# A change to a kernel

A Trainium2 kernel in raw Bass. Each change is traced through the code before it is run; then its result is given, and at the end why.

## The inputs

From the reference program:

~~~python
D_MODEL = 1024
BATCH = 1
SEQ = 1024
DEPTH = 2
GRID_W = 64
CTX_LEN = 256
CHUNK = 128
A_HEADS = 4
A_HEAD_DIM = 128
A_W = A_HEADS * A_HEAD_DIM
B_GROUPS = 4
B_GROUP_DIM = 128
B_W = B_GROUPS * B_GROUP_DIM
AB_IN = 3 * A_W + 2 * B_W
AB_OUT = A_W + B_W
C_HEADS = 16
C_KV_HEADS = 4
C_GROUP = C_HEADS // C_KV_HEADS
C_HEAD_DIM = 64
C_Q_W = C_HEADS * C_HEAD_DIM
C_KV_W = C_KV_HEADS * C_HEAD_DIM
C_IN = 2 * C_Q_W + 2 * C_KV_W
WINDOW = 128
Q_BLOCK = 128
ROPE_BASE = 10000.0
NORM_EPS = 1e-6
NEG_INF = -1e30
N_EVEN = (DEPTH + 1) // 2
N_ODD = DEPTH // 2
DEPTH_2 = 1
D_MIX = D_MODEL
ATTN_WIDTH = D_MIX // 2
HEAD_DIM = 64
N_HEADS = ATTN_WIDTH // HEAD_DIM
CONV_WIDTH = D_MIX - ATTN_WIDTH
CONV_GROUPS = CONV_WIDTH // HEAD_DIM
CONV_K = 31
D_IN = 3 * ATTN_WIDTH + N_HEADS + 2 * CONV_WIDTH
D_FF = int(math.ceil((8 * D_MODEL / 3) / 256) * 256)
N_MOD = 6
EPS = 1e-6
_drawn_inputs = setup_inputs
def setup_inputs(seed=0):
    out = dict(first_inputs(seed))
    for name, value in second_inputs(seed + 1).items():
        if name != "x":
            out[name + "_2"] = value
    return out
def setup_inputs(seed=0):
    import zlib
    import numpy as np
    out = dict(_drawn_inputs(seed))
    spreads = {}
    factors = {'ctx': 4.029,
     'norm_g': 7.674,
     'ada_b': 2.875,
     'v_norm_g': 8.0,
     'spatial_b': 8.0,
     'sink_logit': 8.0,
     'final_g': 2.745,
     'conv_b_2': 40.727,
     'conv_ln_g_2': 16.024,
     'conv_ln_b_2': 64.0,
     'mix_pre_g_2': 3.199,
     'mix_post_g_2': 10.475,
     'ffn_pre_g_2': 3.107,
     'ffn_post_g_2': 12.303,
     'ada_b_2': 3.614}
    for name, (base, spread) in spreads.items():
        noise = np.random.default_rng([zlib.crc32(name.encode()), seed]).standard_normal(out[name].shape)
        drawn = base * np.exp(spread * noise) if base else spread * noise
        out[name] = __import__('jax').numpy.asarray(drawn.astype(out[name].dtype))
    for name, factor in factors.items():
        out[name] = (out[name] * factor).astype(out[name].dtype)
    return out
~~~

## The kernel

This version passes the check below. Parts that the changes do not touch are left out, as marked.

~~~python
import math
from contextlib import ExitStack
import numpy as np
import concourse.bass as bass
from concourse import mybir
F32 = mybir.dt.float32
F32R = mybir.dt.float32r
ALU = mybir.AluOpType
ACT = mybir.ActivationFunctionType
AX = mybir.AxisListType
P = 128
D = 1024
KT = D // P
T = 1024
C = 256
HALF = 512
# ... lines 17 to 33 left out
WSLOTS, RSLOTS = 8, 4
# ... lines 35 to 44 left out
def shape_tables():
# ... lines 46 to 59 left out
    chan = np.concatenate([np.cos(ang), np.sin(ang)], axis=1)
# ... lines 61 to 76 left out
def plan():
# ... lines 78 to 81 left out
    def lin(name, layer, group, part, ws, kts=KT, kind="lin", mid=None, last=False, h="H", **kw):
        tl.append(dict(kind=kind, name=name, layer=layer, group=group, part=part, ws=ws, kts=kts,
                       mid=mid, last=last, h=h, **kw))
    def weights(layer, group, ks=range(KT)):
        return [slot("split", (layer, group, k), None) for k in ks]
    def ev(kind, name, **kw):
        tl.append(dict(kind=kind, name=name, **kw))
    def ada_beside(*vs):
        return [(v, k, x, slot("raw", ("ada", v, k, x), None)) for v in vs for k in range(KT) for x in range(2)]
    def adav(v, n):
        ws = [slot("raw", ("ada", v, k, n), None) for k in range(KT)]
        ev("adav", ("adav", v, n), v=v, n=n, ws=ws)
    ev("params", "params")
    for k in range(KT):
# ... lines 96 to 117 stand in the diff
    lin(("u", "h0"), "ab", "u", "h0", w, last=True, mid=("stat", 0, "c"), midk=6)
    ev("apply", ("apply", 0, "c"), n=0, part="c")
    w = weights("ab", "xb")
    adav(2, 0)
    lin(("xb", "h1"), "ab", "xb", "h1", w, last=True)
# ... lines 123 to 125 left out
    lin(("u", "h1"), "ab", "u", "h1", w, mid=("adac", 2, 0))
# ... lines 127 to 205 left out
    for g in range(2):
# ... lines 207 to 211 left out
        for p in x2:
# ... lines 213 to 217 left out
            early = {(0, "h0"): 6, (0, "h1"): 7}.get((g, p))
# ... lines 219 to 226 left out
    ev("attc", "attc", ada=adas)
    ev("hload", ("hload", 1, "h0"), n=1, part="h0")
# ... lines 229 to 231 left out
    for p in x2:
        for g in (0, 1):
            w = weights("co", g) if (g, p) != (0, "h0") else w_co
            if (g, p) == (0, "h1"):
                ev("statpost", ("statpost", 2, "h0"), n=2, part="h0")
                normed2("h0", 0, range(0, 3))
# ... lines 238 to 247 stand in the diff
    for name, p in (("cv", "h0"), ("cg", "h0"), ("cv", "h1"), ("cg", "h1")):
        if (name, p) == ("cv", "h1"):
# ... lines 250 to 284 left out
    def stats(n, p, mid=False):
# ... lines 286 to 306 left out
    def hidden(ch, p, w, last=True, **kw):
        lin(("fi", ch, p), "fi", ch, p, w, last=last, **kw)
    def hidden_out(ch, p, w, last=True, gs=(0, 1)):
# ... lines 310 to 356 left out
def program(nc, a, marks, old):
    TL, SLOTS = plan()
    ctx = ExitStack()
    with ctx:
        slab = ctx.enter_context(nc.sbuf_tensor("slab", [P, 212000 // 4], F32))
        base = [None]
        def at(name, shape, dt, off):
            return nc.alloc_sbuf_tensor_at(name, [P] + shape, dt, offset=BASE + off)
        BASE = 16512
        HREG, WREG, XREG = 0, 81920, 122880
        MREG = 163840
        HXH, HXL = at("HXH", [KT, T], F32R, HREG), at("HXL", [KT, T], F32R, HREG + 32768)
        HCH, HCL = at("HCH", [KT, C], F32R, HREG + 65536), at("HCL", [KT, C], F32R, HREG + 73728)
        AHH, AHL = at("AHH", [2, T], F32R, HREG + 65536), at("AHL", [2, T], F32R, HREG + 73728)
# ... lines 371 to 376 stand in the diff
        o = [MREG + 32768]
        def small(name, shape, dt=F32):
# ... lines 379 to 382 left out
        TM = [small(f"TM{i}", [HALF]) for i in range(3)]
        SUM, RST = small("SUM", [HALF]), small("RST", [HALF])
        ACCP = [at(f"ACCP{x}", [HALF], F32, MREG + 2048 * x) for x in range(4)]
        ACC = [at(f"ACC{x}", [HALF], F32, MREG + 8192 + 2048 * x) for x in range(2)]
        ACC7 = [at(f"ACC7{x}", [HALF], F32, MREG + 16384 + 2048 * x) for x in range(2)]
# ... lines 388 to 393 left out
        IDF, IDR, ONF = small("IDF", [P]), small("IDR", [P], F32R), small("ONF", [P])
# ... lines 395 to 398 left out
        CS = small("CS", [KT, 4])
# ... lines 400 to 403 left out
        M = MREG
# ... lines 405 to 408 left out
        SBB = at("SBB", [4, P], F32, M + 28672)
        CHH, CHL = at("CHH", [256], F32R, M + 30720), at("CHL", [256], F32R, M + 31744)
        SWRAW = at("SWRAW", [4, P], F32, M + 16384)
        CHRAW = at("CHRAW", [256], F32, M + 18432)
# ... lines 413 to 447 left out
        SUM3 = at("SUM3", [HALF], F32, HREG + 65536)
        SUM2 = {p: at(f"SUM2{p}", [HALF], F32, HREG + 65536 + 2048 * i) for i, p in enumerate(("h0", "h1"))}
# ... lines 450 to 455 left out
        PS = ctx.enter_context(nc.psum_tensor("PS", [P, 8, HALF], F32))
# ... lines 457 to 468 left out
        def did(semaphore, *names, by=1):
            counts[semaphore.name] = counts.get(semaphore.name, 0) + by
            for n in names:
                marks[n] = (semaphore, counts[semaphore.name])
        def so_far(semaphore):
            return counts[semaphore.name]
        def upto(*name):
            return of(*name)[1]
        def of(*name):
            name = name[0] if len(name) == 1 else name
            if not old:
                return products_done, 1
            s, v = old[name]
            return semaphores[s.name], v
        semaphores = {}
        def sem(name):
            semaphores[name] = ctx.enter_context(nc.semaphore(name))
            return semaphores[name]
# ... lines 487 to 492 stand in the diff
        stage_free = [sem(f"stage_free{r}") for r in range(3)]
        h_loaded = [sem(f"h_loaded{k}") for k in range(4)]
        rows_back = [sem(f"rows_back{k}") for k in range(4)]
        split_stored = [sem(f"split_stored{j}") for j in range(4)]
        qk_loaded, v_loaded = ([sem(f"{n}{b}") for b in range(2)] for n in ("qk_loaded", "v_loaded"))
        masks_loaded = sem("masks_loaded")
        v_low_stored = [sem(f"v_low_stored{j}") for j in range(4)]
        q_stored = [sem(f"q_stored{j}") for j in range(4)]
        ab_loaded = [sem(f"ab_loaded{i}") for i in range(6)]
        rq_loaded, g_loaded, ot_stored, nb_loaded = (
            [sem(f"{n}{b}") for b in range(2)]
# ... lines 504 to 508 left out
                IN_HOME.setdefault(HOME[e["name"]], []).extend((e["name"], i) for i in range(len(e.get("ks", range(KT)))))
# ... lines 510 to 517 stand in the diff
                return len(e["ks"]) * (2 if k == "sum" and e["n"] == 2 else 1)
            if k in ("sum",):
# ... lines 520 to 522 left out
            if k == "spat":
                return 4
            if k == "kv":
                return 2 if e["part"] == "c" else 4
            if k == "tok" and l == "ab":
# ... lines 528 to 540 left out
        def tm_before(name, i):
            if name in HOME:
                ring = IN_HOME[HOME[name]]
                n = ring.index((name, i))
                return [ring[n - 3]] if n >= 3 else []
            n = TMAT[(name, i)]
            return [TMID[n - 3]] if n >= 3 else []
        def tm(name, i, w=HALF, p0=0, p1=P):
            if name in HOME:
                return bank(HOME[name], 1 + IN_HOME[HOME[name]].index((name, i)) % 3, w, p0, p1)
            return TM[TMAT[(name, i)] % 3][p0:p1, 0:w]
# ... lines 552 to 558 stand in the diff
            return (RST0[part] if n == 0 else RST2[part] if n == 2 else RST)[:, 0:w]
        def tcount(z, which):
# ... lines 561 to 576 left out
        TB = {w: {x: n for n, x in enumerate(TILES[w])} for w in "cf"}
# ... lines 578 to 588 left out
        splits = [n for n, x in enumerate(SLOTS) if x[0] == "split" and x[1][:2] != ("b2", "f")]
        WPOS = {n: i % WSLOTS for i, n in enumerate(splits)}
# ... lines 591 to 597 stand in the diff
                    order.append((e["mid"], e))
            if e["kind"] in ("attc", "attf") or (e["kind"] == "conv" and e["i"] == -3):
# ... lines 600 to 602 left out
        setof, prev, lastin = {}, {}, {0: None, 1: None}
        cur, only = 0, None
        for name, e in order:
            if e["kind"] == "conv":
                setof["conv"], only = cur, 1 - cur
# ... lines 608 to 638 left out
        def bank(name, b, n=HALF, p0=0, p1=P):
            return PS[p0:p1, 4 * setof[name] + b, 0:n]
# ... lines 641 to 654 left out
        def cols(name, i=0, n=None):
            b, m = ROWS[name]
            return PC[:, b + i:b + i + (n or m)]
# ... lines 658 to 677 left out
        HMAKER = {"ab": ("apply", 0), "abo": ("ysplit", 0), "c": ("apply", 1), "co": ("hload", 1),
                  "b2": ("apply", 2), "wo": ("hload", 2), "fi": ("apply", 4)}
        block = ctx.enter_context(nc.Block())
        @block.sync
        def _(sp):
# ... lines 683 to 693 stand in the diff
                                  ("ada_b", a["ada_b"].rearrange("l (k p) -> (l k) p", p=P)),
                                  ("c", a["c"].rearrange("b (k p) -> (b k) p", p=P)),
                                  ("c_ctx", a["c_ctx"].rearrange("(k p) -> k p", p=P)),
# ... lines 697 to 701 left out
                                     "ffn_pre_g_2", "ffn_post_g_2", "ada_b_2")],
                                  ("conv_w_2", a["conv_w_2"].rearrange("l j (k p) -> (l j k) p", p=P))):
# ... lines 704 to 725 stand in the diff
                    for j in range(4):
                        sp.wait_ge(q_stored[j], upto("qst", ("q", 1, "h1"), j))
# ... lines 728 to 731 left out
                for x in range(2):
                    for half in range(2):
                        src = QXD[x][64 * half:64 * half + 64, 2 * kv:2 * kv + 2, hf * HALF:(hf + 1) * HALF]
# ... lines 735 to 737 left out
            def load_g(b):
                kv, hf = b // 2, b % 2
                if b >= 2:
                    sp.wait_ge(vector_done, upto("og", b - 2))
                else:
                    for j in range(3):
                        sp.wait_ge(*of("tm", (("g", 1, "h1"), 1 + j)))
                    sp.wait_ge(vector_done, upto("XW", 1))
                    sp.wait_ge(products_done, upto("job", ("g", 1, "h1")))
                sp.dma_start(GT[b % 2][:, :, :],
                             GD[:, 2 * kv:2 * kv + 2, hf * HALF:(hf + 1) * HALF]).then_inc(g_loaded[b % 2], 16)
# ... lines 749 to 790 left out
            def load_rows(n):
# ... lines 792 to 795 left out
                for pair in (range(4) if n == 1 else (0, 2, 3, 1)):
# ... lines 797 to 806 left out
                    sp.dma_start(LR[0][:, 2 * pair:2 * pair + 2, :],
                                 OD[:, 2 * pair:2 * pair + 2, 0:HALF]).then_inc(rows_back[pair], 16)
# ... lines 809 to 814 stand in the diff
                    if c // 8 < 6:
# ... lines 816 to 837 left out
            for n, (kind, src, _) in enumerate(SLOTS):
                beside(n)
                r = n % RSLOTS
                if n >= RSLOTS:
                    sp.wait_ge(*of("rawfree", n - RSLOTS))
# ... lines 843 to 845 left out
                rows = slice(k * P, (k + 1) * P)
                if l == "ada":
                    v, n2 = g, src[3]
                    m, c0 = (a["ada_w"][v // 3], (v % 3) * D) if v < 6 else (a["ada_w_2"][0], (v - 6) * D)
                    s = [m[rows, c0 + n2 * HALF:c0 + (n2 + 1) * HALF]]
                elif l == "ab":
                    c0 = ("u", "v", "ga", "xb", "gb").index(g) * HALF
# ... lines 853 to 859 left out
                elif l == "c":
                    c0 = 1024 if g == "kv" else (0 if g[0] == "q" else 1536) + g[1] * HALF
                    s = [a["w_in_c"][0][rows, c0:c0 + HALF]]
                elif l == "b2":
                    c0 = {"q2": 0, "k2": 512, "v2": 1024, "f": 1536, "cv": 1544, "cg": 2056}[g]
# ... lines 865 to 885 left out
        def _(pool):
            g = nc.gpsimd
            def split(n):
                r, m = n % RSLOTS, HALF
                pool.wait_ge(raw_loaded[n % RSLOTS], upto("raw", n))
                if SLOTS[n][1][:2] == ("b2", "f"):
                    g.tensor_scalar(WFH[:, :], RAW[:, r, 0:8 * KT], 1.0, 0.0, ALU.mult, ALU.add).then_inc(gpsimd_done, 1)
# ... lines 893 to 899 left out
                else:
                    pool.wait_ge(products_done, upto("job", ("ada", 0)))
                sw = WPOS[n]
                g.tensor_scalar(WH[:, sw, 0:m], RAW[:, r, 0:m], 1.0, 0.0, ALU.mult, ALU.add).then_inc(gpsimd_done, 1)
                did(gpsimd_done, ("whi", n))
                pool.wait_ge(gpsimd_done, so_far(gpsimd_done))
# ... lines 906 to 908 left out
            def split_until(n):
                while done[0] < min(n, len(SLOTS)):
# ... lines 911 to 916 stand in the diff
            did(gpsimd_done, "eps2")
# ... lines 918 to 921 left out
            def ada_tile(v, k, x, n):
                acc, cond = ada_acc(v, None, x)[:, :], CS[:, k, 2:3] if v >= 6 else CS[:, k, 0:1]
                pool.wait_ge(raw_loaded[n % RSLOTS], upto("raw", n))
                if k == 0:
                    g.tensor_scalar(acc, RAW[:, n % RSLOTS, :], cond, 0.0, ALU.mult, ALU.add).then_inc(gpsimd_done, 1)
                else:
                    pool.wait_ge(gpsimd_done, so_far(gpsimd_done))
                    tmp = ATMP[1 if v < 8 else 0 if v < 11 else 2][:, :]
                    g.tensor_scalar(tmp, RAW[:, n % RSLOTS, :], cond, 0.0, ALU.mult, ALU.add).then_inc(gpsimd_done, 1)
                    did(gpsimd_done, ("ada_product", v, k, x))
                    pool.wait_ge(gpsimd_done, upto("ada_product", v, k, x))
                    g.tensor_tensor(acc, tmp, acc, ALU.add).then_inc(gpsimd_done, 1)
                did(gpsimd_done, ("ada_acc", v, None, k, x), ("rawfree", n))
            for e in TL:
                if e["kind"] == "conv":
                    ahead = sorted({x["ws"][-1] for x in TL[TL.index(e):] if x.get("ws")})
                    split_until(ahead[0] + 1)
                    for x, t_ in CONV_TAPS[slice(*CONV_SHARES.get(e["i"], (0, 0)))]:
# ... lines 940 to 947 left out
                        g.tensor_tensor(dst, CTMP[t_ % 4][:, :], ACC3[:, x, :], ALU.add).then_inc(gpsimd_done, 1)
# ... lines 949 to 957 left out
                    for tile in e["ada"]:
# ... lines 959 to 1000 left out
        def _(pe):
            mm = nc.tensor.matmul
# ... lines 1003 to 1007 left out
            def stat(name, n, part):
# ... lines 1009 to 1029 left out
            def ada_sums(name, v, n):
                for job_before in prev[name]:
                    pe.wait_ge(*of("free", job_before))
                for x in range(2):
                    pe.wait_ge(*of("ada_acc", v, n, KT - 1, x))
                    for j in range(4):
                        c0 = 2 * (4 * n + j) + x if n is not None else 2 * (4 * x + j)
# ... lines 1037 to 1065 left out
            for e in TL:
# ... lines 1067 to 1072 left out
                if kind not in ("attc", "attf", "stat") and not by_bank and name not in STARTED:
                    for job_before in prev[name]:
                        pe.wait_ge(*of("free", job_before))
                if kind == "params":
                    pe.wait_ge(rows_loaded, upto("rows"))
                    for b in range(3):
                        nr = (P, 64, 124)[b]
                        ins = nc.tensor.transpose(PS[:, 0, b * P:b * P + nr], PROW[0:nr, b, :], IDF[0:nr, 0:nr])
                    ins.then_inc(products_done, 1)
                    did(products_done, ("job", name))
# ... lines 1083 to 1114 stand in the diff
                        ins = nc.tensor.transpose(bank(name, 0)[:, h * P:(h + 1) * P], SWRAW[:, h, :], IDF[:, :])
                    ins.then_inc(products_done, 1)
                    did(products_done, ("job", name))
                elif kind == "stat":
                    stat(name, e["n"], e["part"])
                elif kind in ("lin", "tok", "kv"):
# ... lines 1121 to 1123 left out
                    for at_ in range(STARTED.get(name, 0), kts):
# ... lines 1125 to 1135 left out
                        if kind == "lin":
                            for j in range(4):
                                if f and by_bank:
                                    pe.wait_ge(*of("freeb", prev[name][0], j))
# ... lines 1140 to 1144 left out
                        elif kind == "tok":
                            for tb in range(n // P):
                                if f and by_bank:
                                    pe.wait_ge(*of("freeb", prev[name][0], tb))
# ... lines 1149 to 1162 left out
                        nm = []
# ... lines 1164 to 1203 left out
                elif kind == "dft":
                    for x, r in enumerate((e["odd"], e["odd"] + 2)):
                        for q in range(2):
                            for i in range(2):
# ... lines 1208 to 1211 left out
                                for cs in range(2):
                                    w_ = slice(cs * 256, cs * 256 + 256)
                                    for b in range(2):
                                        c0 = (2 * b + q) * 256 + cs * P
# ... lines 1216 to 1221 left out
                elif kind == "dftc":
                    pe.wait_ge(vector_done, upto("AB", 9))
                    hc = [x[:, :, :].rearrange("p k c -> p (k c)") for x in (HCH, HCL)]
                    for kt in range(2):
                        n = e["ws"][kt]
                        pe.wait_ge(gpsimd_done, upto("w", n))
                        for cs in range(2):
                            w_ = slice(cs * 256, cs * 256 + 256)
                            for g in range(4):
                                c0 = kt * D + g * 256 + cs * P
# ... lines 1232 to 1244 left out
                elif kind == "attc":
# ... lines 1246 to 1248 left out
                    for u in range(max(tiles) + PV_LAG["c"] + 1):
# ... lines 1250 to 1252 left out
                        if s < 32:
                            kv, i = s // 8, s % 8
                            sb = 2 * (u % 2)
# ... lines 1256 to 1260 left out
                            p0 = 1 if i in (0, 7) else 0
# ... lines 1262 to 1276 left out
                        for z, ti in tiles.get(u - PV_LAG["c"], []):
                            tb, p_ = TB["c"][z, ti], key_blocks(z)[ti]
                            kv, i = z // 8, z % 8
                            blk = 8 + p_ - 3 if p_ >= 3 else (p_ - 1 if i == 0 else 5 + p_ if i == 7 else i - 1 + p_)
                            last = ti == tile_count(z, "c") - 1
# ... lines 1282 to 1303 left out
                elif kind == "attf":
                    pe.wait_ge(scalar_done, upto("masks2"))
                    tiles = spread("f")
                    for u in range(max(tiles) + PV_LAG["f"] + 1):
# ... lines 1308 to 1312 left out
                        if s < 16:
# ... lines 1314 to 1316 left out
                            sb = 2 * (u % 2)
# ... lines 1318 to 1334 left out
                        for z, j in tiles.get(u - PV_LAG["f"], []):
                            tb, hd, G = TB["f"][z, j], z // 2, z % 2
                            c0 = max(0, j - 4 * G) * P
                            last = j == 4 * G + 3
# ... lines 1339 to 1363 left out
        def _(act):
# ... lines 1365 to 1387 left out
            def weights_high2(z, j):
                tb, c0 = TB["f"][z, j], max(0, j - 4 * (z % 2)) * P
# ... lines 1390 to 1415 left out
            def store_o(act, b):
                act.wait_ge(vector_done, upto("og", b))
                kv, hf = b // 2, b % 2
# ... lines 1419 to 1433 left out
            def pv2_act(z):
# ... lines 1435 to 1439 left out
                A(OTT2[a_, :], PS[b_, 6 + z % 2, :], ACT.Copy).then_inc(scalar_done, 1)
# ... lines 1441 to 1446 left out
            for e in TL:
                kind, name = e["kind"], e["name"]
                part = e.get("part")
# ... lines 1450 to 1461 stand in the diff
                    act.wait_ge(rows_loaded, upto("rows"))
# ... lines 1463 to 1482 stand in the diff
                    did(scalar_done, "swh")
                    A(CHH[:, :], CHRAW[:, :], ACT.Copy).then_inc(scalar_done, 1)
                    did(scalar_done, "smallh")
                elif kind == "sum":
                    n = e["n"]
# ... lines 1488 to 1494 stand in the diff
                        for job_before in home_before(name, i):
                            act.wait_ge(*of("free", job_before))
                        for use_before in tm_before(name, i):
                            act.wait_ge(*of("tm", use_before))
# ... lines 1499 to 1501 left out
                    if n == 2:
                        for i, k in enumerate(e["ks"]):
                            for use_before in tm_before(name, 4 + i):
                                act.wait_ge(*of("tm", use_before))
                            A(tm(name, 4 + i, w), xs(part, k), ACT.Square, scale=col("final_g", k)).then_inc(scalar_done, 1)
                            did(scalar_done, ("sqg", n, part, k))
                elif kind in ("stat", "statpost"):
                    n = e["n"]
                    w = PARTS[part][1]
                    nm = ("stat", n, part)
                    act.wait_ge(products_done, upto("job", nm))
                    act.wait_ge(gpsimd_done, upto("eps"))
                    if n == 2:
                        act.wait_ge(gpsimd_done, upto("eps2"))
                        A(RST2[part][:, 0:w], bank(nm, 1, w), ACT.Sqrt, scale=1.0 / D, bias=EPT2[:, :]).then_inc(scalar_done, 1)
                        did(scalar_done, ("sqrt", n, part))
                        A(R1[part][:, 0:w], bank(nm, 0, w), ACT.Sqrt, scale=1.0 / D, bias=EPT[:, :]).then_inc(scalar_done, 1)
                        did(scalar_done, ("sq1", n, part), ("free", nm))
                    else:
                        A((RST0[part] if n == 0 else RST2[part] if n == 2 else RST)[:, 0:w], bank(nm, 0, w), ACT.Sqrt, scale=1.0 / D, bias=EPT[:, :]).then_inc(scalar_done, 1)
                        did(scalar_done, ("sqrt", n, part), *([] if nm in IN_HOME else [("free", nm)]))
                elif kind == "apply":
                    n = e["n"]
                    w = PARTS[part][1]
                    for i, k in enumerate(e.get("ks", range(KT))):
                        act.wait_ge(vector_done, upto("t", n, part, k))
# ... lines 1528 to 1541 stand in the diff
                        act.dma_start(XCD, XC[:, :, :]).then_inc(spilled, 16)
                        did(spilled, ("spill", n), by=16)
                    act.dma_start(XR, XX[:, :, :]).then_inc(spilled, 16)
                    did(spilled, ("spill", n), by=16)
                    if n == 1:
                        act.wait_ge(vector_done, upto("AB", 9))
                        act.dma_start(ROPE[:, :, :], a["t_rope"]).then_inc(tables_loaded, 16)
                        did(tables_loaded, "rope", by=16)
                elif kind == "reload":
                    n = e["n"]
                    if n == 0:
                        act.wait_ge(vector_done, upto("H", "ysplit", 0, "c", 7))
                        act.wait_ge(scalar_done, so_far(scalar_done))
                        act.dma_start(XC[:, :, :], XCD).then_inc(x_loaded, 16)
# ... lines 1556 to 1562 left out
                    act.dma_start(XX[:, :, :], XR).then_inc(x_loaded, 16)
                    did(x_loaded, ("reload", n), by=16)
                elif kind in ("lin", "tok", "kv"):
# ... lines 1566 to 1570 left out
                    if layer == "ab" and group == "xb" and part == "h0":
                        act.wait_ge(spilled, upto("spill", 0))
                        A(XX[:, 4:8, 0:HALF], PS[:, 4 * setof[name]:4 * setof[name] + 4, :], ACT.Copy).then_inc(scalar_done, 1)
# ... lines 1574 to 1576 left out
                    elif layer == "ab" and group == "xb":
                        act.wait_ge(products_done, upto("job", ("chan", "x", 3)))
# ... lines 1579 to 1607 left out
                    elif layer == "c" and group == "kv":
# ... lines 1609 to 1620 left out
                        for j in range(2):
# ... lines 1622 to 1626 left out
                            c0 = T if part == "c" else off
# ... lines 1628 to 1947 left out
        def _(dve):
# ... lines 1949 to 1982 left out
            def gated(b):
                if True:
                    dve.wait_ge(vector_done, so_far(vector_done))
                    dve.wait_ge(g_loaded[b % 2], upto("gl", b))
                    v.tensor_tensor(OT[b % 2][:, :, :], OT[b % 2][:, :, :], GT[b % 2][:, :, :], ALU.mult).then_inc(vector_done, 1)
                    did(vector_done, ("og", b))
            def pv2_dve(z):
# ... lines 1990 to 1994 left out
                v.tensor_tensor(OT2[(hd // 2) % 2][a_, G * HALF:(G + 1) * HALF], PS[a_, 6 + z % 2, :], OTT2[a_, :], ALU.add).then_inc(vector_done, 1)
                did(vector_done, ("ota2", z), ("pvfree", "f", z), ("free", "attf"))
            def low_rows(n, part, ks):
                b = 0 if part == "h0" else 1
                for k in ks:
# ... lines 2000 to 2012 left out
                    did(vector_done, ("H", "hload", n, part, k))
            CO_LOW = {129: [0], 133: [1], 134: [2, 3]}
            WO_LOW = {71: [7], 72: [6], 73: [5, 4]}
            for e in TL:
                kind, name = e["kind"], e["name"]
# ... lines 2018 to 2024 stand in the diff
                                        SWH[:, :, :].rearrange("p h q -> p (h q)").bitcast(F32), ALU.subtract).then_inc(vector_done, 1)
                    did(vector_done, ("free", name))
                    v.tensor_tensor(CHL[:, :], CHRAW[:, :], CHH[:, :].bitcast(F32), ALU.subtract).then_inc(vector_done, 1)
                    did(vector_done, "small_split")
                elif kind == "adav":
                    vv, n = e["v"], e["n"]
                    for k in range(KT):
                        for x in range(2):
                            w_ = e["ws"][k]
                            dve.wait_ge(raw_loaded[w_ % RSLOTS], upto("raw", w_))
                            c_, acc, raw = CS[:, k, x:x + 1], ada_acc(vv, n, x)[:, :], RAW[:, w_ % RSLOTS, :]
                            if k == 0:
                                v.tensor_scalar(acc, raw, c_, None, ALU.mult).then_inc(vector_done, 1)
                            else:
                                dve.wait_ge(vector_done, upto("ada_acc", vv, n, k - 1, x))
                                v.scalar_tensor_tensor(acc, raw, c_, acc, ALU.mult, ALU.add).then_inc(vector_done, 1)
                            did(vector_done, ("ada_acc", vv, n, k, x), ("rawfree", w_))
                elif kind in ("adac", "adapost"):
# ... lines 2043 to 2050 left out
                    for c_ in range(2 if kind == "adac" or n is not None else 1):
                        v.tensor_tensor(MOD[:, vv, c_, ks], src[:, c_, ks], ab[:, ks], ALU.add).then_inc(vector_done, 1)
# ... lines 2053 to 2055 left out
                    dve.wait_ge(vector_done, so_far(vector_done))
# ... lines 2057 to 2146 left out
                elif kind in ("lin", "tok", "kv"):
# ... lines 2148 to 2211 left out
                    elif layer == "c" and group == "kv":
                        dve.wait_ge(products_done, upto("job", name))
                        per = 1 if part == "c" else 2
                        c0 = T if part == "c" else off
# ... lines 2216 to 2283 left out
                elif kind == "spat":
# ... lines 2285 to 2287 left out
                    for h in range(4):
# ... lines 2289 to 2292 left out
                        sb = SBB[:, h:h + 1, :].broadcast_to([P, nt, P])
# ... lines 2294 to 2495 left out
                elif kind == "attf":
                    tiles = spread("f")
                    def low2(z, j):
                        tb, c0 = TB["f"][z, j], max(0, j - 4 * (z % 2)) * P
# ... lines 2500 to 2569 left out
~~~

## The check

Each version is built for the chip and then run in the instruction-level simulator with its race detector on. The run must end, and the outputs must be finite and agree with the reference within bounds. A version can fail by a data race, a semaphore race, a deadlock, NaN or inf, wrong values, a read of memory that it has not written, or a refusal by the build. The simulator fills memory that was never written with NaN and refuses most reads of bytes that still belong to an earlier tile.

## Change 1, to the kernel above

~~~diff
--- before.py
+++ after.py
@@ -96,22 +96,23 @@
         ev("tx", ("tx", k), k=k)
     ev("sum", ("sum", 0, "h0"), n=0, part="h0")
     ev("ada", ("ada", 0), v=0)
-    ev("stat", ("stat", 0, "h0"), n=0, part="h0")
+    ev("txc", "txc")
     ev("sum", ("sum", 0, "h1"), n=0, part="h1")
+    for p in ("h0", "h1"):
+        ev("stat", ("stat", 0, p), n=0, part=p)
     ev("ada", ("ada", 1), v=1)
     for v in range(2):
         ev("adac", ("adac", v), v=v)
     ev("spill", ("spill", 0), n=0)
     ev("apply", ("apply", 0, "h0"), n=0, part="h0")
-    ev("small", "small")
-    ev("statpost", ("statpost", 0, "h1"), n=0, part="h1")
     ev("sum", ("sum", 0, "c"), n=0, part="c")
     x3 = ("h0", "h1", "c")
     def chans(p):
         for half in {"a": (0, 1), "b": (2, 3), "c": (0,)}[p]:
             ev("chan", ("chan", "c" if p == "c" else "x", half), part="c" if p == "c" else "x", half=half)
     w = weights("ab", "xb")
-    lin(("xb", "h0"), "ab", "xb", "h0", w, last=True, mid=("stat", 0, "h1"), midk=6)
+    lin(("xb", "h0"), "ab", "xb", "h0", w, last=True)
+    ev("small", "small")
     ev("apply", ("apply", 0, "h1"), n=0, part="h1")
     ev("statpost", ("statpost", 0, "c"), n=0, part="c")
     w = weights("ab", "u")
@@ -238,10 +239,10 @@
             late = {(0, "h0"): 8, (1, "h0"): 10, (1, "h1"): 9}.get((g, p))
             if late:
                 ev("adapost", ("adapost", late, None), v=late, n=None)
+            if (g, p) == (0, "h0"):
+                ev("hload", ("hload", 1, "h1"), n=1, part="h1")
             lin(("co", g, p), "co", g, p, w, last=True, midk=4,
                 mid=("adac", late, None) if late else ("stat", 2, "h0"))
-            if (g, p) == (0, "h0"):
-                ev("hload", ("hload", 1, "h1"), n=1, part="h1")
             if (g, p) == (0, "h1"):
                 normed2("h0", 1, range(3, 8))
             ev("sum", ("sum", 2, p, g), n=2, part=p, ks=range(4 * g, 4 * g + 4))
@@ -371,6 +372,9 @@
         XRAW = at("XRAW", [10, D], F32, HREG)
         WH, WL = at("WH", [WSLOTS, HALF], F32R, WREG), at("WL", [WSLOTS, HALF], F32R, WREG + 16384)
         RAW = at("RAW", [RSLOTS, HALF], F32, WREG + 32768)
+        AROW = [at(f"AROW{v}", [D], F32, MREG + (10240, 2048)[v]) for v in range(2)]
+        COND, PICK = at("COND", [KT, 32], F32, MREG + 6144), at("PICK", [2], F32, MREG + 7168)
+        SUM1 = at("SUM1", [HALF], F32, MREG + 22528)
         EARLY = [at("EARLY0", [16, HALF], F32, WREG), at("EARLY1", [16, HALF], F32, HREG + 40960)]
         XX, XC = at("XX", [KT, T], F32, XREG), at("XC", [KT, C], F32, XREG + 32768)
         WFH, WFL = (at(f"WF{x}", [8 * KT], F32R, XREG + 32768 + 256 * i) for i, x in enumerate("HL"))
@@ -487,6 +491,7 @@
         products_done, scalar_done = sem("products_done"), sem("scalar_done")
         vector_done, gpsimd_done = sem("vector_done"), sem("gpsimd_done")
         rows_loaded, x_loaded, tables_loaded = sem("rows_loaded"), sem("x_loaded"), sem("tables_loaded")
+        ctx_loaded = sem("ctx_loaded")
         late_loaded, spilled, cum_stored = sem("late_loaded"), sem("spilled"), sem("cum_stored")
         raw_loaded = [sem(f"raw_loaded{r}") for r in range(RSLOTS)]
         early_loaded = [[sem(f"early_loaded{v}{q}") for q in range(4)] for v in range(2)]
@@ -510,8 +515,6 @@
         def uses(e):
             k, l, g = e["kind"], e.get("layer"), e.get("group")
             w4 = 2 if e.get("part") == "c" else 4
-            if k == "ada":
-                return 2
             if e["name"] in HOME:
                 return 0
             if k in ("sum", "apply") and "ks" in e:
@@ -552,7 +555,7 @@
         def home_before(name, i):
             return prev[HOME[name]] if name in HOME and IN_HOME[HOME[name]].index((name, i)) < 3 else []
         def sum_of(n, part):
-            return SUM2[part] if n == 2 else SUM3 if n == 3 else SUM
+            return SUM2[part] if n == 2 else SUM3 if n == 3 else SUM1 if (n, part) == (0, "h1") else SUM
         def rstd_of(n, part, w=HALF):
             if ("stat", n, part) in IN_HOME:
                 return bank(("stat", n, part), 0, w)
@@ -591,7 +594,7 @@
         WPREV = {n: splits[i - WSLOTS] for i, n in enumerate(splits) if i >= WSLOTS}
         order = []
         for e in TL:
-            if e["kind"] in ("params", "tx", "ada", "adac", "stat", "lin", "tok", "kv", "chan", "spat", "dft",
+            if e["kind"] in ("params", "tx", "txc", "ada", "adac", "stat", "lin", "tok", "kv", "chan", "spat", "dft",
                              "dftc", "out", "small", "adasum"):
                 order.append((e["name"], e))
                 if e.get("mid"):
@@ -683,11 +686,6 @@
             with nc.allow_non_contiguous_dma(reason="small parameters"):
                 sp.dma_start(IDF[:, :], a["t_ident"]).then_inc(rows_loaded, 16)
                 did(rows_loaded, "rows", by=16)
-                x_rows = a["x"].rearrange("b (t p) d -> p (b t) d", p=P)
-                c_rows = a["ctx"].rearrange("b (t p) d -> p (b t) d", p=P)
-                for b in range(2):
-                    sp.dma_start(XRAW[:, 4 * b:4 * b + 4, :], x_rows[:, 4 * b:4 * b + 4, :]).then_inc(x_loaded, 16)
-                    did(x_loaded, "xraw", by=16)
                 sp.dma_start(SM[0:8, 48:49], a["b_f_2"].rearrange("l h -> h l")).then_inc(rows_loaded, 16)
                 did(rows_loaded, "rows", by=16)
                 for name, src in (("norm_g", a["norm_g"].rearrange("l (k p) -> (l k) p", p=P)),
@@ -704,22 +702,24 @@
                     r, n = ROWS[name]
                     sp.dma_start(PROW[r % P:r % P + n, r // P, :], src).then_inc(rows_loaded, 16)
                     did(rows_loaded, "rows", by=16)
-            sp.dma_start(XRAW[:, 8:10, :], c_rows).then_inc(x_loaded, 16)
-            did(x_loaded, "xraw", by=16)
             for v in range(2):
+                if v:
+                    sp.dma_start(XRAW[:, 8:10, :], a["ctx"].rearrange("b (t p) d -> p (b t) d", p=P)).then_inc(ctx_loaded, 16)
+                    did(ctx_loaded, "ctx", by=16)
                 for i in range(16):
                     m, k, n2 = a["ada_w"][0], i // 2, i % 2
                     sp.dma_start(EARLY[v][:, i, :], m[k * P:(k + 1) * P, v * D + n2 * HALF:v * D + (n2 + 1) * HALF]
                                  ).then_inc(early_loaded[v][i // 4], 16)
                     did(early_loaded[v][i // 4], ("early", v, i // 4), by=16)
-            sp.dma_start(SWRAW[:, :, :], a["spatial_w"].rearrange("l h q p -> q (l h) p")).then_inc(tables_loaded, 16)
-            did(tables_loaded, "smallraw", by=16)
-            sp.dma_start(CHRAW[:, :], a["t_chan"]).then_inc(tables_loaded, 16)
-            did(tables_loaded, "smallraw", by=16)
-            sb = a["spatial_b"].rearrange("l h q -> (l h q)")
-            sp.dma_start(SBB[:, :, :].rearrange("p h q -> p (h q)"),
-                         sb.partition_broadcast(P)).then_inc(tables_loaded, 16)
-            did(tables_loaded, "smallraw", by=16)
+            def load_small():
+                sp.dma_start(SWRAW[:, :, :], a["spatial_w"].rearrange("l h q p -> q (l h) p")).then_inc(tables_loaded, 16)
+                did(tables_loaded, "smallraw", by=16)
+                sp.dma_start(CHRAW[:, :], a["t_chan"]).then_inc(tables_loaded, 16)
+                did(tables_loaded, "smallraw", by=16)
+                sb = a["spatial_b"].rearrange("l h q -> (l h q)")
+                sp.dma_start(SBB[:, :, :].rearrange("p h q -> p (h q)"),
+                             sb.partition_broadcast(P)).then_inc(tables_loaded, 16)
+                did(tables_loaded, "smallraw", by=16)
             def load_q(b):
                 kv, hf = b // 2, b % 2
                 if b < 2:
@@ -809,6 +809,8 @@
                     did(rows_back[pair], ("lr", n, "h0", pair), by=16)
             def beside(n):
                 c, f = n - first_ada(8), n - first_wo
+                if n == RSLOTS:
+                    load_small()
                 if c == -8:
                     load_q(0)
                 if 0 <= c <= 48 and c % 8 == 0:
@@ -911,6 +913,8 @@
                     if SLOTS[done[0]][0] == "split":
                         split(done[0])
                     done[0] += 1
+            g.memset(COND[:, :, :], 0.0).then_inc(gpsimd_done, 1)
+            did(gpsimd_done, "cond0")
             g.memset(ONF[:, :], 1.0).then_inc(gpsimd_done, 1)
             did(gpsimd_done, "ones")
             g.memset(EPT2[:, :], EPS * EPS).then_inc(gpsimd_done, 1)
@@ -1083,32 +1087,42 @@
                 elif kind == "tx":
                     pe.wait_ge(x_loaded, upto("xraw"))
                     pe.wait_ge(rows_loaded, upto("rows"))
-                    for tb in range(10):
+                    for tb in range(8):
                         ins = nc.tensor.transpose(bank(name, tb // 4)[:, (tb % 4) * P:(tb % 4 + 1) * P],
                                                   XRAW[:, tb, e["k"] * P:(e["k"] + 1) * P], IDF[:, :])
                     ins.then_inc(products_done, 1)
                     did(products_done, ("job", name))
+                elif kind == "txc":
+                    pe.wait_ge(ctx_loaded, upto("ctx"))
+                    for k in range(KT):
+                        for tb in range(2):
+                            c0 = (k % 2) * C + tb * P
+                            ins = nc.tensor.transpose(bank(name, k // 2)[:, c0:c0 + P],
+                                                      XRAW[:, 8 + tb, k * P:(k + 1) * P], IDF[:, :])
+                    ins.then_inc(products_done, 1)
+                    did(products_done, ("job", name))
                 elif kind == "ada":
-                    pe.wait_ge(scalar_done, upto("cs"))
-                    cond = 0 if e["v"] < 6 else 2
-                    for i in range(16):
-                        k, b = i // 2, i % 2
-                        if i % 4 == 0:
-                            pe.wait_ge(*of("early", e["v"], i // 4))
-                        ins = mm(bank(name, b, p1=2), CS[:, k, cond:cond + 2], EARLY[e["v"]][:, i, :],
-                                 start=k == 0, stop=k == KT - 1)
+                    pe.wait_ge(scalar_done, upto("cond"))
+                    for part_sum in range(2):
+                        for q in range(2):
+                            pe.wait_ge(*of("early", e["v"], 2 * part_sum + q))
+                        for b in range(2):
+                            for r in range(4):
+                                k = 4 * part_sum + r
+                                ins = mm(bank(name, b, p0=32 * r, p1=32 * r + 32), COND[:, k, :], EARLY[e["v"]][:, 2 * k + b, :],
+                                         start=part_sum == 0, stop=part_sum == 1, skip_group_check=True)
                     ins.then_inc(products_done, 1)
                     did(products_done, ("job", name))
                 elif kind == "adasum":
                     ada_sums(name, e["v"], e["n"])
                 elif kind == "adac":
                     pe.wait_ge(scalar_done, upto("arow", e["v"]))
-                    an = ("ada", e["v"])
+                    pe.wait_ge(vector_done, upto("pick"))
                     for k in range(KT):
-                        ins = mm(bank(name, 0)[:, 2 * k:2 * k + 2], tm(an, k // 4, p1=2)[:, (k % 4) * P:(k % 4 + 1) * P],
-                                 IDF[0:2, 0:2], start=True, stop=True)
+                        ins = mm(bank(name, 0)[:, 2 * k:2 * k + 2], AROW[e["v"]][:, k * P:(k + 1) * P], PICK[:, :],
+                                 start=True, stop=True)
                     ins.then_inc(products_done, 1)
-                    did(products_done, ("job", name), ("tm", (an, 0)), ("tm", (an, 1)))
+                    did(products_done, ("job", name))
                 elif kind == "small":
                     pe.wait_ge(tables_loaded, upto("smallraw"))
                     for h in range(4):
@@ -1450,12 +1464,20 @@
                 if "scalar_done" in counts:
                     act.wait_ge(scalar_done, so_far(scalar_done))
                 if kind == "params":
+                    for b in range(2):
+                        act.dma_start(XRAW[:, 4 * b:4 * b + 4, :],
+                                      a["x"].rearrange("b (t p) d -> p (b t) d", p=P)[:, 4 * b:4 * b + 4, :]).then_inc(x_loaded, 16)
+                        did(x_loaded, "xraw", by=16)
                     act.wait_ge(products_done, upto("job", name))
                     A(PC[:, 0:192], PS[:, 0, 0:192], ACT.Copy).then_inc(scalar_done, 1)
                     did(scalar_done, "pc0")
                     A(PC[:, 256:380], PS[:, 0, 256:380], ACT.Copy).then_inc(scalar_done, 1)
                     did(scalar_done, "pc", ("free", name))
                     act.wait_ge(scalar_done, so_far(scalar_done))
+                    act.wait_ge(gpsimd_done, upto("cond0"))
+                    for j, nm in enumerate(("c", "c_ctx")):
+                        A(COND[:, :, j], cols(nm), ACT.Silu).then_inc(scalar_done, 1)
+                        did(scalar_done, "cond")
                     for j, nm in enumerate(("c", "c_ctx", "c_2", "c_2")):
                         A(CS[:, :, j], cols(nm), ACT.Silu).then_inc(scalar_done, 1)
                         did(scalar_done, "cs")
@@ -1463,20 +1485,22 @@
                     A(IDR[:, :], IDF[:, :], ACT.Copy).then_inc(scalar_done, 1)
                     did(scalar_done, "idr")
                 elif kind == "tx":
+                    k = e["k"]
+                    if k % 2 == 0:
+                        act.wait_ge(products_done, upto("job", name))
+                        A(XX[:, k, :].rearrange("p (b n) -> p b n", n=HALF), PS[:, 4 * setof[name]:4 * setof[name] + 2, :],
+                          ACT.Copy).then_inc(scalar_done, 1)
+                        did(scalar_done, ("X", 0, k), ("free", name))
+                elif kind == "txc":
                     act.wait_ge(products_done, upto("job", name))
-                    k = e["k"]
-                    A(XX[:, k, :].rearrange("p (b n) -> p b n", n=HALF), PS[:, 4 * setof[name]:4 * setof[name] + 2, :],
-                          ACT.Copy).then_inc(scalar_done, 1)
-                    did(scalar_done, ("xt", k))
-                    A(XC[:, k, :], bank(name, 2, C), ACT.Copy).then_inc(scalar_done, 1)
-                    did(scalar_done, ("X", 0, k), ("free", name))
+                    A(XC[:, :, :].rearrange("p k n -> p (k n)"),
+                      PS[:, 4 * setof[name]:4 * setof[name] + 4, :].rearrange("p b n -> p (b n)"), ACT.Copy).then_inc(scalar_done, 1)
+                    did(scalar_done, "xc", ("free", name))
                 elif kind == "ada":
                     act.wait_ge(products_done, upto("job", name))
-                    for i in range(2):
-                        for use_before in tm_before(name, i):
-                            act.wait_ge(*of("tm", use_before))
-                        A(tm(name, i, p1=2), bank(name, i, p1=2), ACT.Copy).then_inc(scalar_done, 1)
-                        did(scalar_done, ("arow", e["v"]), ("free", name))
+                    A(AROW[e["v"]][:, :].rearrange("p (b n) -> p b n", n=HALF), PS[:, 4 * setof[name]:4 * setof[name] + 2, :],
+                      ACT.Copy).then_inc(scalar_done, 1)
+                    did(scalar_done, ("arow", e["v"]), ("free", name))
                 elif kind == "small":
                     act.wait_ge(products_done, upto("job", name))
                     A(SWH[:, :, :].rearrange("p h q -> p (h q)"), bank(name, 0), ACT.Copy).then_inc(scalar_done, 1)
@@ -1488,7 +1512,9 @@
                     w = PARTS[part][1]
                     for i, k in enumerate(e.get("ks", range(KT))):
                         src = xs(part, k) if n in (0, 1, 2, 4) else ys(part, k)
-                        if n == 0:
+                        if n == 0 and part == "c":
+                            act.wait_ge(scalar_done, upto("xc"))
+                        elif n == 0:
                             act.wait_ge(*of("X", n, k))
                         else:
                             act.wait_ge(*of("X", n, part, k))
@@ -1528,14 +1554,16 @@
                         if n in HREADERS and part in HREADERS[n]:
                             act.wait_ge(products_done, upto("job", HREADERS[n][part]))
                         elif n == 0:
-                            act.wait_ge(products_done, upto("job", ("tx", 7)))
+                            act.wait_ge(products_done, upto("job", "txc"))
                             act.wait_ge(products_done, upto("job", ("adac", 1)))
                         A(hs(part, k, 0), tm(name, i, w), ACT.Identity, bias=shift(n, part, k)).then_inc(scalar_done, 1)
                         did(scalar_done, ("hi", n, part, k))
                 elif kind == "spill":
                     n = e["n"]
                     if n == 0:
-                        act.wait_ge(scalar_done, upto("X", n, 7))
+                        for k in (6, 7):
+                            act.wait_ge(*of("X", n, k))
+                        act.wait_ge(scalar_done, upto("xc"))
                     else:
                         act.wait_ge(vector_done, upto("XW", n))
                     if n == 0:
@@ -2018,7 +2046,22 @@
                 part = e.get("part")
                 if "vector_done" in counts:
                     dve.wait_ge(vector_done, so_far(vector_done))
-                if kind == "small":
+                if kind == "params":
+                    dve.wait_ge(rows_loaded, upto("rows"))
+                    for r in range(1, 4):
+                        if r > 1:
+                            dve.wait_ge(vector_done, so_far(vector_done))
+                        v.tensor_tensor(PICK[:, :], IDF[:, 0:2] if r == 1 else PICK[:, :], IDF[:, 32 * r:32 * r + 2],
+                                        ALU.add).then_inc(vector_done, 1)
+                        did(vector_done, "pick")
+                elif kind == "tx":
+                    k = e["k"]
+                    if k % 2:
+                        dve.wait_ge(products_done, upto("job", name))
+                        v.tensor_scalar(XX[:, k, :].rearrange("p (b n) -> p b n", n=HALF),
+                                        PS[:, 4 * setof[name]:4 * setof[name] + 2, :], 1.0, None, ALU.mult).then_inc(vector_done, 1)
+                        did(vector_done, ("X", 0, k), ("free", name))
+                elif kind == "small":
                     dve.wait_ge(scalar_done, upto("swh"))
                     dve.wait_ge(scalar_done, upto("smallh"))
                     v.tensor_tensor(SWL[:, :, :].rearrange("p h q -> p (h q)"), bank(name, 0),
~~~

### Trace

1. Hunks in order.
 - Plan: adds "txc"; `("stat",0,"h1")` becomes a standalone event after stat h0; "small" moves behind lin (xb,h0); `hload 1 h1` moves before lin co (0,h0).
 - Buffers: AROW0 at MREG+10240..14336, AROW1 at 2048..6144, COND at 6144..7168, PICK at 7168..7176, SUM1 at 22528..24576.
 - Semaphores: adds ctx_loaded. "ada" no longer takes two TM slots. `sum_of` uses SUM1. "txc" enters the bank order.
 - SP: x loads move to ACT, the ctx load goes behind EARLY[0], and the small loads go to `beside(4)`.
 - GpSimd: memset of COND.
 - PE: tx does 8 transposes, txc does 16, ada runs in four column tiles, adac multiplies AROW by PICK.
 - ACT: x DMAs, COND, even tx, txc, AROW; new waits in sum, apply and spill.
 - DVE: builds PICK and evacuates odd tx.

2. The ada product. `COND[:, k, :]` is [128,32] and the output is partitions 32r..32r+32 of bank b. For part_sum 0, r=0..3 gives k=0..3 with `start`. For part_sum 1, k=4..7 accumulates. Could the start at r=1 clear r=0's bits? The Trainium skill's PSUM page says the clear covers bank × written quadrant, and each r owns one quadrant, so the four groups are independent. EARLY index 2k+b runs 0..7, then 8..15. The waits cover q=0,1, then q=2,3, and quarter q holds indices 4q..4q+3. All 16 tiles are covered. Starts at 0/32/64/96 match the column-tile rule on the TensorE page.

3. Does AROW contain unwritten rows? M=32 writes every partition of each quadrant, and banks 0 and 1 are both written. Columns 2..31 of COND are zero by the GpSimd memset. ACT waits `upto("cond0")` before it writes columns 0 and 1. PE waits "cond", whose mark is the second Silu and therefore covers both. The rows of AROW other than 32r and 32r+1 are zeros, not NaN.

4. PICK. r=1 writes IDF[:,0:2]+IDF[:,32:34]; r=2 and r=3 add 64:66 and 96:98, with a wait on vector_done before each. PICK[p,j]=1 exactly for p=32r+j. adac then gives out[m,j] = sum over r of AROW[32r+j, k*128+m], the full eight-term sum for c (j=0) and c_ctx (j=1). PE waits on vector_done at value 3. The output columns 2k..2k+1 are the same as before. Each adac product is one matmul, so a later start clearing bits destroys no sum.

5. PE used to wait "cs" before ada; now it waits "cond", which precedes the CS writes. Who then protects CS for adav on DVE? DVE follows adac. Its PE job waits `("arow", v)` on scalar_done, a value above that of "cs", with ACT waiting on its own count at each event. The order holds. For GpSimd `ada_tile`, slots behind the eight adav slots are loaded only after `rawfree` of n-4. The first four such slots wait on adav reads, which DVE runs after adac. The same chain puts GpSimd's ACCP writes (0..8192) after adac has read AROW1 and PICK. ACC1 (10240..12288) overlies AROW0, but DVE reaches adav only after handling adac 0 and 1. The exact handling lines are left out, though DVE's additions need the adac bank results.

6. tx evacuation. k=0 goes to ACT and k=1 to DVE, up to k=6 on ACT and k=7 on DVE. Each marks `("X",0,k)` and `("free", name)` on its own semaphore, and PE uses `of("free", ...)`, which returns the right semaphore. Sum waits `of("X", n, k)`. Spill waits for 6 and 7 through `of`; each counter covers its earlier k, and "xc" covers XC. A left-out reader that named scalar_done with `upto("X",0,k)` would mismatch; none is printed. The DVE apply reads sit behind sqrt values that follow the sums.

7. txc. k=0 writes bank 0 columns 0..255, k=1 writes 256..511, and k=7 writes bank 3 columns 256..511. The flat position is k*256+tb*128, the layout of XC as [8,256]. The four banks are one set, and "txc" is in the order list so `prev` exists. XRAW occupies HREG 0..40960 and EARLY1 starts at 40960. Apply waits for job txc and job adac 1 before writing H there, which closes the overwrite. Sum c waits "xc".

8. x_loaded. ACT now adds 32 for x in "params", before its wait on the params job, so PE's tx cannot wait on an unissued load. The ctx load has its own semaphore, so x_loaded at 32 cannot be reached by ctx bytes. Reload increments come far later and behind consumers of x.

9. Do the small loads at `beside(4)` block? They stand before the wait `rawfree` of slot 0, so SP issues them unconditionally after slot 3. PE reaches "small" after lin (xb,h0), whose split slots are loaded by the same SP loop. No cycle forms. SWRAW (16384..18432), CHRAW (18432..19456) and SBB (28672..30720) miss all the new buffers. tables_loaded gets 48 here and "rope" only later.

10. Stats. Stat h0 reads SUM and stat h1 reads SUM1, so sum h1 no longer depends on stat h0. Results go to RST0[part], one per part. If stat (0,h1) were a HOME, its set would be freed only by apply h1, while adac needs the set earlier. The HOME contents and the set-assignment lines are left out. RST0 exists for n==0, which points to SBUF storage, and the printed lines show no blocking. Sum c reuses SUM; its guard is left out, and PE completes stat h0 before stat h1 in either order.

11. TM numbering. Dropping ada's two uses and adac's two "tm" marks goes together, and TMAT is rebuilt from `uses`. `load_g` names the items 1..3 of (g,1,h1), which are three consecutive uses and cover all three buffers whatever the residue.

12. hload 1 h1 now precedes lin co (0,h0) on ACT and DVE. Its inputs are stored attention rows, not results of co, so evacuation of co (0,h0) is delayed rather than blocked. The loading lines that could tie LR reuse to co are left out.

13. Weighing: the arithmetic of the four-way ada sum, its bank clears, the CS handoff, the XRAW overwrite and the x_loaded counts all close. The riskiest new accesses are AROW and COND laid under ACC and ACCP; `pe.wait_ge(scalar_done, upto("arow", e["v"]))` with the raw-slot chain closes them. The remaining risk lies in left-out HOME and row-loading lines. The forecast is a pass.

Verdict before the run: it passes the check (chance of passing: 77 in 100).

### Result

The version passed the check. It also gave the right result on a Trainium2 chip.

## Why change 1 passed

A near version deadlocked:

~~~text
DeadlockException: Deadlock detected!
simulate(): machine quiescent with 10 timeline(s) still parked — deadlock:
  Core 0: DVE waits for an instruction of its own.
  Core 0: DVE is stuck at I-23437 (TensorTensor, kernel.py:2054): vector_done (Sem102) is 1 and must be >= 3. DVE I-23437 (TensorTensor, kernel.py:2054) would add 1, but DVE is stuck at it; 1955 more instructions would add to it.
  Core 0: SP is stuck at I-289 (DMACopy, kernel.py:885): gpsimd_done (Sem103) is 5 and must be >= 7. PL I-1878 (TensorScalarPtr, kernel.py:905) would add 1, but PL is stuck at it; 1349 more instructions would add to it.
[cut]
~~~

From that version to this one:

~~~diff
--- before.py
+++ after.py
@@ -2051,5 +2051,5 @@
                     for r in range(1, 4):
                         if r > 1:
-                            dve.wait_ge(vector_done, upto("pick"))
+                            dve.wait_ge(vector_done, so_far(vector_done))
                         v.tensor_tensor(PICK[:, :], IDF[:, 0:2] if r == 1 else PICK[:, :], IDF[:, 32 * r:32 * r + 2],
                                         ALU.add).then_inc(vector_done, 1)
~~~

The easiest place to break is the PICK loop, whose three adds sit on one queue and each count on vector_done. `of` returns `old[name]`, the mark recorded by an earlier build pass. `did` overwrites a repeated name, so "pick" there means its last value, 3. That suits PE, whose `pe.wait_ge(vector_done, upto("pick"))` needs all three adds. Inside the loop it would be fatal.

The near version waited `upto("pick")` there. At r=2 only one add had run, so the message reads "vector_done (Sem102) is 1 and must be >= 3", and "DVE is stuck at it". The rule comes from the code and the message together.

The passing line, `dve.wait_ge(vector_done, so_far(vector_done))`, takes the running count: 1 at r=2 and 2 at r=3. Both are already issued, and each still orders the read of PICK after the previous write. The Trainium skill's Vector page asks for such a semaphore, since the DRAIN does not make a same-engine read-after-write safe.

The stalls of PL and SP are likely downstream: odd "tx" banks are freed by DVE, PE then cannot reach job ("ada", 0), the split waits for that job, and SP waits on gpsimd_done. The product itself holds because each r owns its own quadrant.

The trace in hindsight. Step 4 lay on the deciding lines: it counted a wait before r=2 and r=3 and PE's wait at value 3, but did not say why `so_far` differs from `upto` inside the loop. Steps 2, 3, 5 and 7 close the other real risks: quadrant clears, zeroed COND, the CS handoff and the XRAW overwrite.

Step 10 rested on left-out HOME and set-assignment lines, step 12 on left-out row-loading lines, and step 5 partly on the left-out slot order. The result settles these doubts for this version: no deadlock or race appeared in the simulator, and the chip gave the right result.

To carry over. When several instructions record the same mark name and wait on their own engine's semaphore between them, check whether the wait resolves to the running count or to the name's last recorded value, which the engine has not yet reached.
